# A change to a kernel

A Trainium2 kernel in Tile. Each change is traced through the code before it is run; then its result is given, and at the end why.

## The inputs

From the reference program:

~~~python
D_MODEL = 2048
BATCH = 1
SEQ = 256
DEPTH = 1
HEAD_DIM = 128
DIL_GROUPS = ((128, 1), (512, 4), (2048, 16))
HEADS_PER_DIL_GROUP = 4
N_HEADS_A = HEADS_PER_DIL_GROUP * len(DIL_GROUPS)
N_HEADS_B = 4
WIDTH_A = N_HEADS_A * HEAD_DIM
WIDTH_B = N_HEADS_B * HEAD_DIM
A_OUT = HEADS_PER_DIL_GROUP * HEAD_DIM
D_IN = 3 * WIDTH_A + 3 * WIDTH_B + 2 * D_MODEL
D_FF = 5632
CONV_WIDTH = 3
PLE_DIM = 256
BLOCK = 128
RMS_EPS = 1e-6
ALIBI_MAX = 8.0
N_Q_HEADS = 16
N_KV_HEADS = 2
HEAD_DIM_2 = 64
Q_PER_KV = N_Q_HEADS // N_KV_HEADS
WINDOW = 128
ATTN_WIDTH = N_Q_HEADS * HEAD_DIM_2
KV_WIDTH = N_KV_HEADS * HEAD_DIM_2
SSM_GROUP = 16
SSM_GROUPS = 32
SSM_WIDTH = SSM_GROUP * SSM_GROUPS
SSM_STATE = 64
DT_MIN = 0.001
DT_MAX = 0.1
IN_COLS = ATTN_WIDTH + 2 * KV_WIDTH + SSM_WIDTH + 2 * D_MODEL
NEG_BIG = -1e30
_drawn_inputs = setup_inputs
def setup_inputs(seed=0):
    out = dict(first_inputs(seed))
    for name, value in second_inputs(seed + 1).items():
        if name != "x":
            out[name + "_2"] = value
    return out
def setup_inputs(seed=0):
    import zlib
    import numpy as np
    out = dict(_drawn_inputs(seed))
    spreads = {}
    factors = {'conv_b': 6.741,
     'attn_norm_g_2': 8.0,
     'b_in_2': 8.0,
     'attn_sinks_2': 8.0,
     'ssm_a_re_2': 64.0,
     'ssm_a_im_2': 64.0,
     'ssm_log_dt_2': 64.0,
     'ssm_b_re_2': 64.0,
     'ssm_b_im_2': 64.0,
     'ssm_c_re_2': 64.0,
     'ssm_c_im_2': 64.0,
     'b_glu_2': 8.0,
     'ffn_norm_g_2': 5.733,
     'conv_b_2': 8.0,
     'final_norm_g_2': 7.775}
    for name, (base, spread) in spreads.items():
        noise = np.random.default_rng([zlib.crc32(name.encode()), seed]).standard_normal(out[name].shape)
        drawn = base * np.exp(spread * noise) if base else spread * noise
        out[name] = __import__('jax').numpy.asarray(drawn.astype(out[name].dtype))
    for name, factor in factors.items():
        out[name] = (out[name] * factor).astype(out[name].dtype)
    return out
~~~

## The kernel

This version passes the check below. Parts that the changes do not touch are left out, as marked.

~~~python
import math
from collections import deque
from contextlib import ExitStack
import numpy as np
import concourse.bass as bass
import concourse.tile as tile
from concourse import mybir
F32 = mybir.dt.float32
F32R = mybir.dt.float32r
BF16 = mybir.dt.bfloat16
I32 = mybir.dt.int32
AF = mybir.ActivationFunctionType
OP = mybir.AluOpType
AX = mybir.AxisListType
PSUM = bass.MemoryType.PSUM
D = 2048
DFF = 5632
EPS = 1e-6
BIG = 3e32
NB = DFF // 512
RAW_BUFS = 4
HL_BUFS = 4
LEAD = 3
T4_BUFS = 25
SLOW_BUDGET = 1.7
DEBT = 4.0
WARM = (4, 2, 3)
FIRST_SIZES = [1, 1, 2, 2, 2]
X_PIECES = {0: [0], 2: [1], 3: [2], 4: [3], 5: [4, 5], 6: [6, 7]}
BG_AT_ONCE = 2
def shape_constants():
    i = np.arange(128)
    d = (i[:, None] - i[None, :]).astype(np.float64)
    blocks = []
    for dil in (1, 4, 16):
        diag = np.where((d >= 0) & (d % dil == 0), d, BIG)
        off = d + 128
        off = np.where((off % dil == 0) & ((off <= 128) if dil == 1 else True), off, BIG)
        blocks += [off, diag]
    tri = (i[:, None] >= i[None, :]).astype(np.float64)
    ones = np.ones((128, 128))
    before = np.where(i[:, None] < i[None, :], 0.0, -1e30)
    neg = np.concatenate([before, np.zeros((128, 128)), before], 1)
    diag2 = np.where(d >= 0, d, BIG)
    off2 = np.where(d < 0, d + 128, BIG)
    par = np.zeros((128, 128))
    par[:, 0] = (i // 16) % 2 == 0
    par[:, 1] = (i // 16) % 2 == 1
    return np.concatenate(blocks + [tri, ones, neg, off2, diag2, np.eye(128), par], 1).astype(np.float32)
C_DIST, C_TRI, C_ONES, C_NEG, C_D2, C_ID, C_PAR = 0, 768, 896, 1024, 1408, 1664, 1792
SLOPES_1 = np.exp2(-8.0 * np.arange(1, 13, dtype=np.float32) / np.float32(12)).astype(np.float32)
SLOPES_2 = np.exp2(-8.0 * np.arange(1, 17, dtype=np.float32) / np.float32(16)).astype(np.float32)
def operand(x):
    return x[:, 0], x[:, 1], x
class Unit:
    def __init__(self, chunks, n, evac, pre=None, turned=False, mid=None, tail=0):
        self.mid, self.tail, self.kept = mid, tail, []
        self.chunks, self.n, self.evac, self.pre, self.turned = chunks, n, evac, pre, turned
        self.kh = 1024 // n if turned else 2
        self.banks = n // 128 if turned else 2
    def matmuls(self, nc, ps, ops, hi, lo, first, end, left):
        nk, n = len(ops), self.n
        if left < self.tail:
            self.kept.append((ops, hi, lo, first, end))
            for t in range(2 if end else 0):
                for x in self.kept:
                    self.products(nc, ps, *x, [(k, t) for k in range(len(x[0]))])
                if t == 0:
                    self.mid(ps)
            return
        order = [(k, t) for k in range(nk) for t in range(self.banks)]
        if end:
            order.sort(key=lambda kt: kt[1])
        half = len(order) // 2
        self.products(nc, ps, ops, hi, lo, first, end, order[:half])
        if self.mid and end:
            self.mid(ps)
        self.products(nc, ps, ops, hi, lo, first, end, order[half:])
    def products(self, nc, ps, ops, hi, lo, first, end, order):
        nk, n = len(ops), self.n
        for k, t in order:
            xh, xl, both = ops[k]
            s = slice(t * 128, t * 128 + 128)
            start, stop = first and k == 0, end and k == nk - 1
            if self.turned:
                nc.tensor.matmul(ps[t], hi[:, k, s], both, start=start, stop=False)
                nc.tensor.matmul(ps[t][:, 0:256], lo[:, k, s], xh, start=False, stop=stop)
            else:
                o = ps[t][:, :n]
                nc.tensor.matmul(o, xl[:, s], hi[:, k, :n], start=start, stop=False)
                nc.tensor.matmul(o, xh[:, s], hi[:, k, :n], start=False, stop=False)
                nc.tensor.matmul(o, xh[:, s], lo[:, k, :n], start=False, stop=stop)
class Prog:
    def __init__(self, tc, ctx, ins, out, tap=None):
        self.tc, self.nc, self.ins, self.out = tc, tc.nc, ins, out
        self.tap = tap or (lambda *a: None)
        pool = lambda name, bufs=1, **k: ctx.enter_context(tc.tile_pool(name=name, bufs=bufs, **k))
        self.p_raw = pool("raw", RAW_BUFS)
        self.p_hl = pool("hl", HL_BUFS)
        self.p_t4 = pool("t4", T4_BUFS)
        self.p_b16 = pool("b16", 2)
        self.p_row = pool("row", 2)
        self.p_sm = pool("sm", 4)
        self.p_c = pool("const", 1)
        self.p_acc = pool("acc", 4, space=PSUM)
        self.p_tp = pool("tp", 2, space=PSUM)
        self.p_ms = pool("ms", 2, space=PSUM)
        self.items = []
        self.fg = deque()
        self.bg = deque()
        self.slow = deque()
        self.born = {}
        self.hs = 0
        self.budget = SLOW_BUDGET
        self.XT = {}
        self.n = 0
        self.pre_dma = {}
    def name(self, s):
        self.n += 1
        return f"{s}_{self.n}"
    def t4(self, shape, dt=F32, name="t"):
        return self.p_t4.tile(shape, dt, name=self.name(name), tag="t4")
    def b16(self, shape, name="b"):
        return self.p_b16.tile(shape, F32, name=self.name(name), tag="b16")
    def sm(self, shape, name="s", dt=F32, bufs=4):
        return self.p_sm.tile(shape, dt, name=self.name(name), tag=f"sm{name}", bufs=bufs)
    def const(self, shape, name, dt=F32):
        return self.p_c.tile(shape, dt, name=name)
    def tp(self, shape):
        return self.p_tp.tile(shape, F32, name=self.name("tp"), tag="tp")
    def ms(self, shape):
        return self.p_ms.tile(shape, F32, name=self.name("ms"), tag="ms")
    def advance(self, q):
        while q:
            try:
                next(q[0])
                return
            except StopIteration:
                q.popleft()
    def job(self, gen):
        self.fg.append(gen)
        self.born[gen] = self.hs
    def charge(self, cost):
        self.budget -= cost
    def stage(self, q, job):
        try:
            self.charge(next(job) or 0)
        except StopIteration:
            q.remove(job)
    def step(self, moved):
        for _ in range(2 if len(self.fg) > 2 else 1):
# ... lines 152 to 165 left out
    def need(self, key):
        while key not in self.XT:
            if self.fg:
                self.advance(self.fg)
            else:
                assert self.bg or self.slow, f"nothing makes {key}"
                self.advance(self.bg or self.slow)
        return self.XT[key]
    def ahead(self, keys):
        moved = False
        for k in keys[self.hs:self.hs + 2]:
            if any(x not in self.XT for x in k):
                self.advance(self.fg)
                moved = True
        return moved
    def wait(self, *keys):
        while any(k not in self.XT for k in keys):
            yield
    def drain(self, q):
        while q:
            self.advance(q)
    def unit(self, w, k0, nk, n0, n, xt, evac, pre=None, sizes=None, turned=False, mid=None, tail=0):
        chunks, c = [], 0
        sizes = list(sizes or [])
        while c < nk:
            m = sizes.pop(0) if sizes else min(2048 // n if turned else 4, nk - c)
            chunks.append((w, k0 + c * 128, m, n0, n, [(xt, c + a) if isinstance(xt, str) else xt[c + a] for a in range(m)]))
            c += m
        self.items.append(Unit(chunks, n, evac, pre, turned, mid, tail))
    def call(self, fn):
        self.items.append(fn)
    def run(self, setup):
# ... lines 198 to 204 left out
        def dma(upto):
            while st["dma"] < min(upto, len(chunks)):
                i = st["dma"]
                w, k0, m, n0, n, _ = chunks[i][2]
                if i in self.pre_dma:
                    self.pre_dma[i]()
                kc = 2 * chunks[i][0].kh
                shape = [128, kc, 2048 // kc]
                raw = self.p_raw.tile(shape, F32, name=f"raw{i}", tag="raw")
                nc.sync.dma_start(raw[:, :m, :n], w[k0:k0 + m * 128, n0:n0 + n].rearrange("(k p) n -> p k n", p=128))
                raws[i] = raw
                st["dma"] += 1
        def split(upto):
            while st["half"] < min(upto, len(halves)):
# ... lines 219 to 223 left out
                hi = self.p_hl.tile([128, kh, 1024 // kh], F32R, name=f"hi{s}", tag="hi")
                lo = self.p_hl.tile([128, kh, 1024 // kh], F32R, name=f"lo{s}", tag="lo")
# ... lines 226 to 233 left out
        for u in self.items:
# ... lines 235 to 240 left out
            for i, c in enumerate(u.chunks):
                _, _, m, _, n, xt = c
                for h in range(0, m, u.kh):
                    ops = [self.need(x) for x in xt[h:h + u.kh]]
                    split(self.hs + 1)
                    if ps is None:
                        ps = [self.p_acc.tile([128, 512], F32, name=self.name("acc"), tag="acc")
# ... lines 248 to 262 left out
    def transpose(self, out, in_):
        n = in_.shape[0]
        self.nc.tensor.transpose(out, in_, self.ident[:n, :n])
    def cols(self, specs, ahead=2, wait=3):
        nc = self.nc
        pend = deque()
        for spec in list(specs) + [None] * ahead:
            if spec is not None:
                rows, dst = spec
                r = self.p_row.tile([128, 128], F32, name=self.name("rows"), tag="rows", bufs=3)
# ... lines 273 to 284 left out
    def row_bcast(self, vec):
        r = self.p_row.tile([128, 512], F32, name=self.name("gb"), tag="gb")
        n = vec.shape[-1]
        self.nc.gpsimd.dma_start(r[:, :n], bass.AP(tensor=vec.tensor, offset=vec.offset, ap=[[0, 128], [1, n]]))
        return r
    def split_to(self, dst, src):
        hi, lo = dst
        self.nc.scalar.activation(hi, src, AF.Copy)
        self.nc.vector.tensor_tensor(lo, src, hi.bitcast(F32), op=OP.subtract)
    def xt_job(self, name, kt0, X, gain=None, nk=4):
        nc = self.nc
        for a0 in range(0, nk, 2):
            m = min(2, nk - a0)
            ps = self.tp([128, 2, 256])
            for a in range(m):
                for t in range(2):
                    self.transpose(ps[:, a, t * 128:(t + 1) * 128], X[:, t, (a0 + a) * 128:(a0 + a + 1) * 128])
            xt = self.t4([128, 2, 2, 256], F32R, name)
            if gain is None:
                self.split_to((xt[:, :m, 0], xt[:, :m, 1]), ps[:, :m])
            else:
                for a in range(m):
                    k = kt0 + a0 + a
                    nc.scalar.activation(xt[:, a, 0], ps[:, a], AF.Copy, scale=gain[:, k:k + 1])
                for a in range(m):
                    k = kt0 + a0 + a
                    nc.vector.scalar_tensor_tensor(xt[:, a, 1], ps[:, a], gain[:, k:k + 1], xt[:, a, 0].bitcast(F32),
                                                   op0=OP.mult, op1=OP.subtract)
            for a in range(m):
                self.XT[name, kt0 + a0 + a] = operand(xt[:, a])
            yield
    def rstd_begin(self, ss):
        v = self.sm([128, 2], "v")
        self.nc.vector.tensor_reduce(v, ss[:, :, 0:3], axis=AX.X, op=OP.add)
        self.nc.vector.tensor_scalar(v, v, 0.5 / D, 0.5 * EPS, op0=OP.mult, op1=OP.add)
        return v
    def rstd(self, ss, v, name, urgent=True, cols=(0, 1)):
        nc = self.nc
        e = nc.vector if urgent else nc.gpsimd
        if len(cols) == 1:
            ss, v = ss[:, cols[0]:cols[0] + 1], v[:, cols[0]:cols[0] + 1]
        n = len(cols)
        nc.vector.scalar_tensor_tensor(v, ss[:, :, 3], 0.5 / D, v, op0=OP.mult, op1=OP.add)
        y = self.sm([128, n], "y", I32)
        e.tensor_scalar(y, v.bitcast(I32), -0.5, float(0x5F3759DF - (1 << 22) - (1 << 31)), op0=OP.mult, op1=OP.add)
        y = y.bitcast(F32)
        out = self.const([128, n], name)
        for it in range(3):
            t = self.sm([128, n], "nt")
            y2 = out if it == 2 else self.sm([128, n], "ny")
            if urgent:
                for c in [slice(c, c + 1) for c in range(n)]:
                    e.scalar_tensor_tensor(t[:, c], y[:, c], v[:, c], y[:, c], op0=OP.mult, op1=OP.mult)
                for c in [slice(c, c + 1) for c in range(n)]:
                    e.scalar_tensor_tensor(y2[:, c], t[:, c], -1.5, y[:, c], op0=OP.add, op1=OP.mult)
            else:
                e.tensor_tensor(t, y, y, op=OP.mult)
                e.tensor_tensor(t, t, v, op=OP.mult)
                e.tensor_scalar(t, t, -1.5, None, op0=OP.add)
                e.tensor_tensor(y2, t, y, op=OP.mult)
            y = y2
        return out
    def square(self, ss, t, j, x):
        junk = self.p_row.tile([128, 512], BF16, name=self.name("junk"), tag="junk", bufs=1)
        self.nc.scalar.activation(junk[:, :x.shape[-1]], x, AF.Square, accum_out=ss[:, t, j:j + 1])
    def rows(self, r):
        p = self.tp([128, 2, 128])
        for t in range(2):
            self.transpose(p[:, t], r[:, t:t + 1].to_broadcast([128, 128]))
        o = self.p_row.tile([128, 2, 128], F32, name=self.name("R"), tag="gb")
        self.nc.scalar.activation(o, p, AF.Copy)
        return o.rearrange("p t n -> p (t n)")[:, None, :].to_broadcast([128, 2, 256])
    def sum_parts(self, o, ps):
        for a in range(2):
            self.nc.scalar.activation(o[:, a], ps[a][:, 256:512], AF.Copy)
        for a in range(2):
            self.nc.vector.tensor_tensor(o[:, a], o[:, a], ps[a][:, 0:256], op=OP.add)
    def evac_scaled(self, ps, rstd, name):
        o = self.t4([128, 2, 512], name=name)
        for t in range(2):
            self.nc.scalar.activation(o[:, t, :], ps[t], AF.Copy, scale=rstd[:, t:t + 1])
        return o
def first_block(P):
    nc, I = P.nc, P.ins
    w_in = I["w_in"][0]
    S = {}
    C = I["shape_consts"]
    tok = lambda ap: ap.rearrange("(t p) n -> p t n", p=128)
    def setup():
        warm = P.t4([128, 2, 512], BF16, name="warm")
        nc.vector.memset(warm, 0.0)
        nc.scalar.preload_act_table_set("natural_log_exp_and_others")
        P.ident = P.const([128, 128], "ident")
        nc.sync.dma_start(P.ident, C[:, C_ID:C_ID + 128])
        def warm_up(n):
            p = P.ms([128, 512])
            for _ in range(n):
                nc.tensor.matmul(p, warm[:, 0, :128], warm[:, 1], start=True, stop=True)
        warm_up(WARM[0])
        S["x"] = P.b16([128, 2, D], "x")
        S["ss0"] = P.const([128, 2, 4], "ss0")
        P.g_mix = P.const([128, 16], "g_mix")
        r = P.p_row.tile([128, 128], F32, name=P.name("rows"), tag="rows", bufs=3)
        nc.sync.dma_start(r[:16], I["g_mix_pre"].rearrange("o (r c) -> (o r) c", c=128))
        p = P.tp([128, 16])
        P.transpose(p, r[:16])
        nc.vector.tensor_copy(P.g_mix, p)
        P.job(x_job())
        warm_up(WARM[1])
        def before_first():
            P.advance(P.fg)
            warm_up(WARM[2])
        P.items.insert(0, before_first)
    def load_x(dst, n0, n):
        nc.sync.dma_start(dst[:, :, n0:n0 + n], tok(I["x"][0])[:, :, n0:n0 + n])
    def x_piece(i):
        for j in X_PIECES[i]:
            load_x(S["x"], 256 * j, 256)
    P.pre_dma = {i: (lambda i=i: x_piece(i)) for i in X_PIECES}
    def x_job():
        for j in range(4):
            xj = S["x"][:, :, j * 512:(j + 1) * 512]
            yield from P.xt_job("u", 4 * j, xj, P.g_mix)
        for j in range(4):
            for t in range(2):
                P.square(S["ss0"], t, j, S["x"][:, t, j * 512:(j + 1) * 512])
            yield
        r = P.XT["rstd"] = P.rstd(S["ss0"], P.rstd_begin(S["ss0"]), "rstd0", urgent=False)
        P.XT["rstdq"] = P.const([128, 2], "rstdq")
        nc.vector.tensor_scalar(P.XT["rstdq"], r, 1.0 / math.sqrt(128.0), None, op0=OP.mult)
        yield
        S["cB"] = P.t4([128, 640], name="cB")
        nc.sync.dma_start(S["cB"], C[:, C_TRI:C_TRI + 640])
        S["cA"] = P.t4([128, 768], name="cA")
        nc.sync.dma_start(S["cA"], C[:, C_DIST:C_DIST + 768])
        P.slow.append(columns())
        yield
    def columns():
        rows = lambda ap: ap.rearrange("o (r c) -> (o r) c", c=128)
        P.g_ffn = P.const([128, 16], "g_ffn")
        P.cw1 = P.const([128, 4, 88], "cw1")
        cw = I["conv_w"][0].rearrange("w (r c) -> w r c", c=128)
        specs = [(rows(I["g_ffn_pre"]), P.g_ffn)] + [(cw[w], P.cw1[:, w]) for w in range(3)]
        specs.append((rows(I["conv_b"]), P.cw1[:, 3]))
        yield from P.cols(specs + second_columns(P))
        nc.vector.tensor_scalar(P.bq, P.bq, 0.125, None, op0=OP.mult)
    def alloc_heads(key, how):
        def go():
            S[key] = how()
        return go
    def rows(q):
        if ("R", q) not in S:
            S["R", q] = P.rows(P.need("rstdq" if q else "rstd"))
        return S["R", q]
    def qk(key, n0, q, sizes=None):
        def evac(ps, i):
            o = S[key][:, 2 * i:2 * i + 2]
            P.sum_parts(o, ps)
            def job():
                nc.vector.tensor_tensor(o, o, rows(q), op=OP.mult)
                if i:
                    P.XT[key] = True
                yield
            P.job(job())
        def both(ps):
            for i in range(2):
                evac(ps[2 * i:2 * i + 2], i)
        if sizes:
            P.unit(w_in, 0, 16, n0, 512, "u", both, sizes=sizes, turned=True)
        else:
            for i in range(2):
                P.unit(w_in, 0, 16, n0 + 256 * i, 256, "u", lambda ps, i=i: evac(ps, i), turned=True)
    def vv(key, n0):
        def evac(ps):
            for t in range(2):
                nc.scalar.activation(S[key][:, t], ps[t], AF.Copy, scale=P.need("rstd")[:, t:t + 1])
            P.XT[key] = True
        P.unit(w_in, 0, 16, n0, 512, "u", evac)
    def heads4(name):
        return P.t4([128, 4, 256], name=name)
    def stick(h):
        yield from P.wait("qb", "kb")
        q, k, cB = S["qb"], S["kb"], S["cB"]
        tri, ones, neg = cB[:, 0:128], cB[:, 128:256], cB[:, 256:640]
# ... lines 469 to 471 left out
        z = P.ms([128, 384])
        nc.tensor.matmul(z[:, 0:256], k[:, h, 0:128], q[:, h, :], start=True, stop=True)
        nc.tensor.matmul(z[:, 256:384], k[:, h, 128:256], q[:, h, 128:256], start=True, stop=True)
        buf = P.t4([128, 2, 384], name="stick")
# ... lines 476 to 491 left out
        yield
        yield from P.wait("vb")
        v = S["vb"]
        o = P.ms([128, 256])
# ... lines 496 to 502 left out
    def start_stick():
        P.bg.extend(stick(h) for h in range(4))
    def dilated(s, qt):
        yield from P.wait(*[f"{c}a{g}" for g in range(3) for c in "qkv"])
        nk = 1 + qt
        n = 3 * nk * 128
# ... lines 509 to 550 left out
    P.setup = setup
    for key, n0 in (("qb", 4608), ("kb", 5120)):
        P.call(alloc_heads(key, lambda key=key: heads4(key)))
# ... lines 554 to 558 left out
    def alloc_A():
        big = [P.b16([128, 4, 1024], "qkv") for _ in range(2)]
        for i, key in enumerate(A_keys):
            buf = big[i // 4][:, i % 4] if i < 8 else P.t4([128, 1024], name=key)
            S[key] = buf.rearrange("p (h t) -> p h t", h=2 if key[0] == "v" else 4)
# ... lines 564 to 566 left out
        n0 = {"q": 0, "k": 1536, "v": 3072}[key[0]] + 512 * g
# ... lines 568 to 570 left out
    def gate_unit(c, j):
        def evac(ps):
            gates[c, j] = P.evac_scaled(ps, P.need("rstd"), "g" + c)
        P.unit(w_in, 0, 16, 6144 + (2048 if c == "b" else 0) + 512 * j, 512, "u", evac)
    def branch(c, j):
        def pre():
            g = gates[c, j]
            nc.scalar.activation(g, g, AF.Sigmoid)
        def evac(ps):
            g = gates[c, j]
            for t in range(2):
                nc.vector.tensor_tensor(g[:, t], g[:, t], ps[t], op=OP.mult)
            if c == "b":
                ga = gates.pop(("a", j))
                nc.vector.tensor_tensor(ga, ga, g, op=OP.add)
                gates.pop(("b", j))
                P.job(P.xt_job("mix", 4 * j, ga))
# ... lines 588 to 598 left out
    def start_out():
        S["ss1"] = P.const([128, 2, 4], "ss1")
        S["ss2"] = P.const([128, 2, 4], "ss2")
        P.h = P.b16([128, 2, D], "h")
        for j in range(4):
            load_x(P.h, 512 * j, 512)
        pe = P.t4([128, 2, 256], name="p")
        nc.gpsimd.dma_start(pe, tok(I["p"][0, 0]))
        P.job(P.xt_job("p", 0, pe, nk=2))
    def out_unit(j):
        def pre():
            S["gb", j] = P.row_bcast(I["g_mix_post"][0, 512 * j:512 * (j + 1)])
# ... lines 611 to 626 left out
        P.unit(I["w_out"][0], 0, 16, 512 * j, 512, "mix", evac, pre)
    def normed(name, rstd, fs, gb, gain):
        def add(i):
            if i < 8:
                f, c = fs(i // 2), slice(256 * (i % 2), 256 * (i % 2) + 256)
                for t in range(2):
                    if i >= 6:
                        nc.vector.tensor_tensor(f[:, t, c], f[:, t, c], gb[:, c], op=OP.mult)
                    hi = P.h[:, t, 256 * i:256 * i + 256]
                    nc.vector.scalar_tensor_tensor(hi, f[:, t, c], rstd[:, t:t + 1], hi, op0=OP.mult, op1=OP.add)
        add(0)
        add(1)
        yield
        yield
        for j in range(4):
            for i, _ in enumerate(P.xt_job(name, 4 * j, P.h[:, :, j * 512:(j + 1) * 512], gain)):
                add(2 * j + i + 2)
                if i == 1 and gain is not None:
                    for t in range(2):
                        P.square(S["ss2"], t, j, P.h[:, t, j * 512:(j + 1) * 512])
                yield
    def norm_job(gb):
        yield from normed("h", S["rstd1"], lambda j: fgs[j], gb, P.g_ffn)
        fgs.clear()
        P.XT["rstd_f"] = P.rstd(S["ss2"], P.rstd_begin(S["ss2"]), "rstd2", urgent=False)
        yield
    P.e = {}
    def e_unit(j):
        def evac(ps):
            P.e[j] = P.t4([128, 2, 512], name="e")
            for t in range(2):
                nc.scalar.activation(P.e[j][:, t], ps[t], AF.Copy)
            P.charge(9)
        P.unit(I["w_ple_in"][0], 0, 2, 512 * j, 512, "p", evac, mid=(lambda ps: P.advance(P.fg)) if j % 2 else None)
# ... lines 661 to 665 left out
    def start_ffn():
        S["f"] = P.b16([128, 2, D], "f")
    def down(ps, j, first, last):
        f = S["f"][:, :, j * 512:(j + 1) * 512]
        for t in range(2):
            if first:
                nc.scalar.activation(f[:, t], ps[t], AF.Copy)
            else:
# ... lines 674 to 676 left out
        if last:
            gb = S.pop(("gb", j))
            if j == 2:
                S["v3"] = P.rstd_begin(S["ss3"])
            if j == 3:
                S["rstd3"] = P.rstd(S["ss3"], S["v3"], "rstd3")
# ... lines 683 to 688 left out
    P.call(lambda: S.__setitem__("ss3", P.const([128, 2, 4], "ss3")))
    ffn(P, I["w_up"][0], I["w_down"][0], "h", lambda: P.need("rstd_f"), lambda: P.cw1, AF.Gelu_apprx_tanh, True, down,
        lambda j: S.__setitem__(("gb", j), P.row_bcast(I["g_ffn_post"][0, 512 * j:512 * (j + 1)])),
        lambda: P.slow.append(P.ssm_params()))
    for j in range(2, 4):
        e_unit(j)
    P.ss_x2 = None
    def ple_unit(j):
        def evac(ps):
            if P.ss_x2 is None:
                P.ss_x2 = P.const([128, 2, 4], "ss4")
            g = P.t4([128, 2, 512], name="ple")
            hj = P.h[:, :, j * 512:(j + 1) * 512]
            e = P.e.pop(j)
            for t in range(2):
                nc.scalar.activation(g[:, t], ps[t], AF.Sigmoid)
                nc.vector.tensor_tensor(g[:, t], g[:, t], e[:, t], op=OP.mult)
                nc.vector.tensor_tensor(hj[:, t], hj[:, t], g[:, t], op=OP.add)
            def job():
                yield from P.xt_job("x2", 4 * j, hj, P.g_attn)
                for t in range(2):
                    P.square(P.ss_x2, t, j, hj[:, t])
                if j == 3:
                    P.XT["rstd_x2"] = P.rstd(P.ss_x2, P.rstd_begin(P.ss_x2), "rstd4", urgent=False)
                yield
            P.job(job())
        P.unit(I["w_ple_gate"][0], 0, 16, 512 * j, 512, "h2", evac)
    for j in range(4):
        ple_unit(j)
def ffn(P, w_up, w_down, xt, rstd, cw, gelu, conv_value, down, last_pre, before_last=None, last_how={}):
    nc = P.nc
    R = {}
    def rows():
        if not R:
            R[0] = P.rows(rstd())
        return R[0]
    def conv(src, dst, f):
        c = cw()
        for a in range(2):
            nc.scalar.activation(dst[:, a], src[:, a], AF.Identity, scale=c[:, 2, f + a:f + a + 1],
                                 bias=c[:, 3, f + a:f + a + 1])
        for a in range(2):
            for w, sh in ((1, 1), (0, 2)):
                nc.vector.scalar_tensor_tensor(dst[:, a, sh:], src[:, a, :256 - sh], c[:, w, f + a:f + a + 1],
                                               dst[:, a, sh:], op0=OP.mult, op1=OP.add)
    def features(ps):
        o = P.t4([128, 2, 2, 256], name="up")
        P.sum_parts(o[:, 0], ps)
        return o
    G = {}
    def gate_evac(b):
        def evac(ps):
            o = features(ps)
            def job():
                src, dst = o[:, 0], o[:, 1]
                nc.vector.tensor_tensor(src, src, rows(), op=OP.mult)
                conv(src, dst, 2 * b)
                yield
                nc.scalar.activation(dst, dst, gelu)
                G[b] = dst
            P.job(job())
        return evac
    def value_evac(b):
        def evac(ps):
            o = features(ps)
            def job():
                g = G.pop(b)
                v = o[:, 0]
                nc.vector.tensor_tensor(v, v, rows(), op=OP.mult)
                if conv_value:
                    conv(v, o[:, 1], 44 + 2 * b)
                    v = o[:, 1]
                    yield
                nc.vector.tensor_tensor(g, g, v, op=OP.mult)
                t = P.t4([128, 2, 2, 256], F32R, "gt")
                P.split_to((t[:, :, 0], t[:, :, 1]), g)
                for a in range(2):
                    P.XT[xt + "g", 2 * b + a] = operand(t[:, a])
                yield
            P.job(job())
        return evac
    def ups(b):
        cols = (0, DFF) if conv_value else (DFF, 0)
        if b == 0:
            P.unit(w_up, 0, 16, cols[0], 512, xt, lambda ps: [gate_evac(i)(ps[2 * i:2 * i + 2]) for i in range(2)], turned=True)
        for i in (2 * b, 2 * b + 1):
            if b:
                P.unit(w_up, 0, 16, cols[0] + 256 * i, 256, xt, gate_evac(i), turned=True)
            P.unit(w_up, 0, 16, cols[1] + 256 * i, 256, xt, value_evac(i), turned=True)
    def downs(b0, b1):
        for j in range(4):
            P.unit(w_down, b0 * 512, 4 * (b1 - b0), 512 * j, 512,
                   [(xt + "g", 4 * b0 + k) for k in range(4 * (b1 - b0))],
                   lambda ps, j=j: down(ps, j, b0 == 0, b1 == NB),
                   (lambda j=j: last_pre(j)) if b1 == NB else None,
                   **(last_how if b1 == NB and j == 3 else {}))
# ... lines 785 to 799 left out
    nc, I = P.nc, P.ins
    rows = lambda ap: ap.rearrange("o (r c) -> (o r) c", c=128)
    P.g_attn = P.const([128, 16], "g_attn")
    P.g_ffn2 = P.const([128, 16], "g_ffn2")
    P.cw2 = P.const([128, 4, 44], "cw2")
    P.bq = P.const([128, 8], "bq")
    P.bu = P.const([128, 4], "bu")
    P.bk = P.const([128, 2], "bk")
    P.dskip = P.const([128, 4], "dskip")
# ... lines 809 to 812 left out
    P.sinks = P.const([128, 16], "sinks")
    P.bv = P.const([128, 128], "bv")
    for dst, src in ((P.sinks, I["attn_sinks_2"][0]), (P.bv, b[0, 1152:1280])):
        nc.gpsimd.dma_start(dst, bass.AP(tensor=src.tensor, offset=src.offset, ap=[[0, 128], [1, src.shape[0]]]))
# ... lines 817 to 820 left out
def second_block(P):
    nc, I = P.nc, P.ins
    w_in, b_in = I["w_in_2"][0], I["b_in_2"][0]
    S = {}
    C = I["shape_consts"]
    rstd = lambda: P.need("rstd_x2")
    def ssm_params():
        w = P.t4([128, 64, 16], name="ssmw")
        n_used = [0]
        def col():
            n_used[0] += 1
            return w[:, n_used[0] - 1]
# ... lines 833 to 840 left out
        L = P.t4([128, 1024], name="Lbc")
# ... lines 842 to 848 left out
        r = P.p_row.tile([128, 128], F32, name=P.name("rows"), tag="rows", bufs=3)
# ... lines 850 to 876 left out
        PW = S["PW"] = tab[:, 0:512].rearrange("p (r i j) -> p r i j", r=2, i=16)
        AR = S["AR"] = tab[:, 512:832].rearrange("p (c l h r i) -> p c l h r i", c=2, l=5, h=2, r=2)
# ... lines 879 to 898 left out
        BP = P.t4([128, 2, 16, 32], name="BP")
# ... lines 900 to 911 left out
        BT = S["BT"] = P.t4([128, 2, 4, 128], name="BT")
# ... lines 913 to 918 left out
        CP = P.t4([128, 2, 4, 2, 64], name="CP")
# ... lines 920 to 922 left out
        CT = S["CT"] = P.t4([128, 2, 4, 128], name="CT")
# ... lines 924 to 931 left out
        def cmul(o, a, b, tmp):
            (orr, oi), (xr, xi), (yr, yi) = o, a, b
            tt(tmp[0], xr, yr, OP.mult)
            tt(tmp[1], xi, yi, OP.mult)
            tt(tmp[2], xr, yi, OP.mult)
            tt(tmp[3], xi, yr, OP.mult)
            tt(orr, tmp[0], tmp[1], OP.subtract)
            tt(oi, tmp[2], tmp[3], OP.add)
# ... lines 940 to 959 left out
    P.ssm_params = ssm_params
    def ssm():
        yield from P.wait("ssm", "uT")
        uT, BT, CT, PW, AR = S["uT"], S["BT"], S["CT"], S["PW"], S["AR"]
        tt = lambda o, a, b, op: nc.vector.tensor_tensor(o, a, b, op=op)
        X = P.b16([128, 2, 8, 16, 16], "xs")
        def inputs(hf, i0):
            ps = [P.tp([128, 2, 256]) for _ in range(2)]
            for ri in range(2):
                for a in range(2):
                    kt, sub = 2 * hf + (i0 + a) // 4, (i0 + a) % 4
                    rows = slice(32 * sub, 32 * sub + 32)
                    nc.tensor.matmul(ps[a][:, ri], BT[rows, ri, kt], uT[rows, kt], start=True, stop=True)
            for a in range(2):
                nc.scalar.activation(X[:, :, i0 + a].rearrange("p r j b -> p r (j b)"), ps[a], AF.Copy)
        def outputs(hf, q):
            kt = 2 * hf + q
            p = P.tp([128, 256])
            for sub in range(4):
                o = p[32 * sub:32 * sub + 32]
                for ri in range(2):
                    nc.tensor.matmul(o, CT[:, ri, kt, 32 * sub:32 * sub + 32],
                                     X[:, ri, 4 * q + sub].rearrange("p j b -> p (j b)"), start=ri == 0, stop=ri == 1)
            nc.vector.scalar_tensor_tensor(uT[:, kt], uT[:, kt], P.dskip[:, kt:kt + 1], p, op0=OP.mult, op1=OP.add)
        def level(hf, lev, src, dst):
            n = src.shape[-1]
            A = [AR[:, c, lev, hf, :, :, None].to_broadcast([128, 2, 8, n]) for c in range(2)]
            v = [z[:, :16 * n].rearrange("p (r i b) -> p r i b", r=2, i=8) for z in (m, m2)]
            tt(v[0], A[0], src, OP.mult)
            tt(v[1], A[1], src, OP.mult)
            yield 0.5
            tt(dst, dst, v[0], OP.add)
            for ri in range(2):
                tt(dst[:, ri], dst[:, ri], v[1][:, 1 - ri], OP.add)
            yield 0.6
        def across(hf, i0):
            sh = [128, 4, 15, 15]
            v = [z[:, :900].rearrange("p (i j b) -> p i j b", i=4, j=15) for z in (m, m2)]
            c = [X[:, ri, i0:i0 + 4, 15:16, 0:15].to_broadcast(sh) for ri in range(2)]
            a = [PW[:, ri, 8 * hf + i0:8 * hf + i0 + 4, 0:15, None].to_broadcast(sh) for ri in range(2)]
            x = [X[:, ri, i0:i0 + 4, 0:15, 1:16] for ri in range(2)]
            for ro, ra, rc, op in ((0, 0, 0, OP.add), (0, 1, 1, OP.subtract), (1, 0, 1, OP.add), (1, 1, 0, OP.add)):
                z = v[ra]
                tt(z, a[ra], c[rc], OP.mult)
                yield 1.0
                tt(x[ro], x[ro], z, op)
                yield 1.0
# ... lines 1007 to 1042 left out
        yield
    def features(ps, key, dst, scale, bias, by_step=False):
        tk = P.evac_scaled(ps, rstd(), "tk")
        def job():
            for a0 in (0, 2):
                pt = P.tp([128, 2, 256])
                for a in range(2):
                    for t in range(2):
                        P.transpose(pt[:, a, t * 128:(t + 1) * 128], tk[:, t, (a0 + a) * 128:(a0 + a + 1) * 128])
                for a in range(2):
                    k = a0 + a
                    o, i = dst()[:, k], pt[:, a]
                    if by_step:
                        o, i = o.rearrange("p (j b) -> p b j", j=16), i.rearrange("p (b j) -> p b j", b=16)
                    nc.scalar.activation(o, i, AF.Identity, scale=scale, bias=bias(k))
                yield
            P.XT[key] = True
        P.job(job())
    def proj(n0, n, evac, pre=None):
        P.unit(w_in, 0, 16, n0, n, "x2", evac, pre)
    def alloc(key, shape):
        def go():
            S[key] = P.t4(shape, name=key)
        P.call(go)
# ... lines 1067 to 1077 left out
        def job():
            pt = P.tp([128, 2, 256])
            for g in range(2):
                for t in range(2):
                    P.transpose(pt[:, g, t * 128:(t + 1) * 128], tk[:, t, g].rearrange("p d e -> p (d e)"))
            for g in range(2):
                nc.scalar.activation(S["kd"][:, g], pt[:, g], AF.Identity, bias=P.bk[:, g:g + 1])
            P.XT["kd"] = True
            yield
        P.job(job())
    def alloc_kv():
        t = P.t4([128, 1024], name="kv")
        S["v"] = t[:, 256:512]
        S["kd"] = t[:, 512:1024].rearrange("p (a n) -> p a n", a=2)
        S["d2"] = t[:, 0:256]
        nc.gpsimd.dma_start(S["d2"], C[:, C_D2:C_D2 + 256])
    P.call(alloc_kv)
    proj(1024, 256, kv_evac)
    def window(g, hq, qt):
        yield from P.wait("kd", f"q{g}")
        nk = 1 + qt
        w = nk * 128
# ... lines 1100 to 1164 left out
        P.call(lambda g=g: P.bg.extend(window(g, hq, qt) for hq in range(2) for qt in range(2)))
    gates = {}
    def gate_unit(c, j):
        n0 = {"a": 1792, "s": 3840}[c] + 512 * j
        def pre():
            S["gb", c, j] = P.row_bcast(b_in[n0:n0 + 512])
        def evac(ps):
            gb = S.pop(("gb", c, j))
            o = gates[c, j] = P.t4([128, 2, 512], name="g" + c)
            for t in range(2):
                nc.vector.scalar_tensor_tensor(o[:, t], ps[t], rstd()[:, t:t + 1], gb, op0=OP.mult, op1=OP.add)
            P.charge(1.3)
        proj(n0, 512, evac, pre)
    def branch(c, j):
        def pre():
            g = gates[c, j]
            nc.scalar.activation(g, g, AF.Sigmoid)
        def evac(ps):
            g = gates[c, j]
            for t in range(2):
                nc.vector.tensor_tensor(g[:, t], g[:, t], ps[t], op=OP.mult)
            if c == "s":
                ga = gates.pop(("a", j))
                nc.vector.tensor_tensor(ga, ga, g, op=OP.add)
                gates.pop((c, j))
                P.job(P.xt_job("mg", 4 * j, ga))
        w, nk, xt = {"a": (I["w_branch_attn_2"][0], 8, "at"), "s": (I["w_branch_ssm_2"][0], 4, "sg")}[c]
        P.unit(w, 0, nk, 512 * j, 512, xt, evac, pre)
    def glu_unit(i):
        def evac(ps):
            gb = S["bglu"][:, 512 * i:512 * i + 512]
            o = P.t4([128, 2, 512], name="glu")
            for t in range(2):
                nc.vector.tensor_tensor(o[:, t], ps[t], gb, op=OP.add)
            if i == 0:
                S["glu"] = o
            else:
                nc.scalar.activation(o, o, AF.Sigmoid)
                nc.vector.tensor_tensor(S["glu"], S["glu"], o, op=OP.mult)
                P.job(P.xt_job("sg", 0, S.pop("glu")))
        P.unit(I["w_glu_2"][0], 0, 4, 512 * i, 512, "ys", evac)
    def load_bglu():
        S["bglu"] = P.t4([128, 1024], name="bglu")
        v = I["b_glu_2"][0]
        nc.gpsimd.dma_start(S["bglu"], bass.AP(tensor=v.tensor, offset=v.offset, ap=[[0, 128], [1, 1024]]))
    for c in "as":
        for j in range(4):
# ... lines 1212 to 1218 left out
    for j in range(4):
        branch("s", j)
    S["ss"] = None
    def out_unit(j):
        def evac(ps):
            if S["ss"] is None:
                S["ss"] = P.const([128, 2, 4], "ss5")
            hj = P.h[:, :, j * 512:(j + 1) * 512]
            for t in range(2):
                nc.vector.tensor_tensor(hj[:, t], hj[:, t], ps[t], op=OP.add)
            def job():
                yield from P.xt_job("hx", 4 * j, hj, P.g_ffn2)
                for t in range(2):
                    P.square(S["ss"], t, j, hj[:, t])
                if j == 3:
                    P.XT["rstd_hx"] = P.rstd(S["ss"], P.rstd_begin(S["ss"]), "rstd5", urgent=False)
                yield
            P.job(job())
        P.unit(I["w_out_2"][0], 0, 16, 512 * j, 512, "mg", evac)
    for j in range(4):
        out_unit(j)
    def down(ps, j, first, last):
        hj = P.h[:, :, j * 512:(j + 1) * 512]
        if first and j == 0:
            S["ss6"] = P.const([128, 2, 4], "ss6")
        if last and j == 3:
            final(ps, 1)
            return
        for t in range(2):
            nc.vector.tensor_tensor(hj[:, t], hj[:, t], ps[t], op=OP.add)
            if last:
                P.square(S["ss6"], t, j, hj[:, t])
        if last:
            gb = S.pop(("gb", "final", j))
            if j == 2:
                S["v6"] = P.rstd_begin(S["ss6"])
            for t in range(2):
                nc.vector.tensor_tensor(hj[:, t], hj[:, t], gb, op=OP.mult)
    def final(ps, t):
        h = P.h[:, t]
        nc.vector.tensor_tensor(h[:, 1536:], h[:, 1536:], ps[t], op=OP.add)
        P.square(S["ss6"], t, 3, h[:, 1536:])
        r = P.rstd(S["ss6"], S["v6"], f"rstd6{t}", cols=(t,))
        for j in (0, 1, 3, 2):
            hj = h[:, j * 512:(j + 1) * 512]
# ... lines 1264 to 1273 left out
def two_pi_parts():
    rest, parts = 2 * math.pi, []
    for bits in (11, 11, 11):
        e = math.floor(math.log2(rest))
        q = 2.0 ** (e - bits + 1)
        p = math.floor(rest / q) * q
        parts.append(p)
        rest -= p
    return parts + [float(np.float32(rest))]
_INS = ['x', 'p', 'g_mix_pre', 'w_in', 'w_branch_a', 'w_branch_b', 'w_out', 'g_mix_post', 'g_ffn_pre', 'w_up',
# ... lines 1284 to 1287 left out
def body(tc, ins, out):
    with ExitStack() as ctx:
        P = Prog(tc, ctx, ins, out)
        ctx.enter_context(tc.manual_schedule())
        first_block(P)
        second_block(P)
        P.run(P.setup)
def kernel(**inputs):
# ... lines 1296 to 1301 left out
    for name, a in data.items():
        arrays[f"in_{name}_dram"] = a
        ins[name] = nc.dram_tensor(f"in_{name}_dram", a.shape, mybir.dt.from_np(a.dtype), kind="ExternalInput").ap()
    out = nc.dram_tensor("out_0_dram", (1, 256, D), F32, kind="ExternalOutput").ap()
# ... lines 1306 to 1310 left out
~~~

## The check

Each version is built for the chip and then run in the instruction-level simulator with its race detector on. The run must end, and the outputs must be finite and agree with the reference within bounds. A version can fail by a data race, a semaphore race, a deadlock, NaN or inf, wrong values, a read of memory that it has not written, or a refusal by the build. The simulator fills memory that was never written with NaN and refuses most reads of bytes that still belong to an earlier tile. Tile gives a tile its slot at its first write; tiles of one tag take their slots in the order in which the code first writes them, while other ready work may be reordered; a deadlock over slots is found when the kernel is built.

## Change 1, to the kernel above

~~~diff
--- before.py
+++ after.py
@@ -25,8 +25,8 @@
 SLOW_BUDGET = 1.7
 DEBT = 4.0
 WARM = (4, 2, 3)
-FIRST_SIZES = [1, 1, 2, 2, 2]
-X_PIECES = {0: [0], 2: [1], 3: [2], 4: [3], 5: [4, 5], 6: [6, 7]}
+FIRST_SIZES = [1, 1, 2, 2, 2, 2, 2, 2, 2]
+X_PIECES = {3: [2], 4: [3], 5: [4], 6: [5], 7: [6], 8: [7]}
 BG_AT_ONCE = 2
 def shape_constants():
     i = np.arange(128)
@@ -71,25 +71,29 @@
         order = [(k, t) for k in range(nk) for t in range(self.banks)]
         if end:
             order.sort(key=lambda kt: kt[1])
-        half = len(order) // 2
+        half = 0 if self.turned else len(order) // 2
         self.products(nc, ps, ops, hi, lo, first, end, order[:half])
         if self.mid and end:
             self.mid(ps)
         self.products(nc, ps, ops, hi, lo, first, end, order[half:])
     def products(self, nc, ps, ops, hi, lo, first, end, order):
         nk, n = len(ops), self.n
+        if self.turned:
+            for k, t in order:
+                s = slice(t * 128, t * 128 + 128)
+                nc.tensor.matmul(ps[t], hi[:, k, s], ops[k][2], start=first and k == 0, stop=False)
+            for k, t in order:
+                s = slice(t * 128, t * 128 + 128)
+                nc.tensor.matmul(ps[t][:, 0:256], lo[:, k, s], ops[k][0], start=False, stop=end and k == nk - 1)
+            return
         for k, t in order:
-            xh, xl, both = ops[k]
+            xh, xl, _ = ops[k]
             s = slice(t * 128, t * 128 + 128)
             start, stop = first and k == 0, end and k == nk - 1
-            if self.turned:
-                nc.tensor.matmul(ps[t], hi[:, k, s], both, start=start, stop=False)
-                nc.tensor.matmul(ps[t][:, 0:256], lo[:, k, s], xh, start=False, stop=stop)
-            else:
-                o = ps[t][:, :n]
-                nc.tensor.matmul(o, xl[:, s], hi[:, k, :n], start=start, stop=False)
-                nc.tensor.matmul(o, xh[:, s], hi[:, k, :n], start=False, stop=False)
-                nc.tensor.matmul(o, xh[:, s], lo[:, k, :n], start=False, stop=stop)
+            o = ps[t][:, :n]
+            nc.tensor.matmul(o, xl[:, s], hi[:, k, :n], start=start, stop=False)
+            nc.tensor.matmul(o, xh[:, s], hi[:, k, :n], start=False, stop=False)
+            nc.tensor.matmul(o, xh[:, s], lo[:, k, :n], start=False, stop=stop)
 class Prog:
     def __init__(self, tc, ctx, ins, out, tap=None):
         self.tc, self.nc, self.ins, self.out = tc, tc.nc, ins, out
@@ -318,31 +322,20 @@
         self.nc.vector.tensor_reduce(v, ss[:, :, 0:3], axis=AX.X, op=OP.add)
         self.nc.vector.tensor_scalar(v, v, 0.5 / D, 0.5 * EPS, op0=OP.mult, op1=OP.add)
         return v
-    def rstd(self, ss, v, name, urgent=True, cols=(0, 1)):
+    def rstd(self, ss, v, name, cols=(0, 1)):
         nc = self.nc
-        e = nc.vector if urgent else nc.gpsimd
         if len(cols) == 1:
             ss, v = ss[:, cols[0]:cols[0] + 1], v[:, cols[0]:cols[0] + 1]
         n = len(cols)
         nc.vector.scalar_tensor_tensor(v, ss[:, :, 3], 0.5 / D, v, op0=OP.mult, op1=OP.add)
-        y = self.sm([128, n], "y", I32)
-        e.tensor_scalar(y, v.bitcast(I32), -0.5, float(0x5F3759DF - (1 << 22) - (1 << 31)), op0=OP.mult, op1=OP.add)
-        y = y.bitcast(F32)
+        y = self.sm([128, n], "y")
+        nc.gpsimd.tensor_scalar(y, v, 2.0, -0.5, op0=OP.mult, op1=OP.pow)
+        t = self.sm([128, n], "nt")
         out = self.const([128, n], name)
-        for it in range(3):
-            t = self.sm([128, n], "nt")
-            y2 = out if it == 2 else self.sm([128, n], "ny")
-            if urgent:
-                for c in [slice(c, c + 1) for c in range(n)]:
-                    e.scalar_tensor_tensor(t[:, c], y[:, c], v[:, c], y[:, c], op0=OP.mult, op1=OP.mult)
-                for c in [slice(c, c + 1) for c in range(n)]:
-                    e.scalar_tensor_tensor(y2[:, c], t[:, c], -1.5, y[:, c], op0=OP.add, op1=OP.mult)
-            else:
-                e.tensor_tensor(t, y, y, op=OP.mult)
-                e.tensor_tensor(t, t, v, op=OP.mult)
-                e.tensor_scalar(t, t, -1.5, None, op0=OP.add)
-                e.tensor_tensor(y2, t, y, op=OP.mult)
-            y = y2
+        for c in [slice(c, c + 1) for c in range(n)]:
+            nc.vector.scalar_tensor_tensor(t[:, c], y[:, c], v[:, c], y[:, c], op0=OP.mult, op1=OP.mult)
+        nc.vector.tensor_scalar(t, t, -1.0, 1.5, op0=OP.mult, op1=OP.add)
+        nc.vector.tensor_tensor(out, t, y, op=OP.mult)
         return out
     def square(self, ss, t, j, x):
         junk = self.p_row.tile([128, 512], BF16, name=self.name("junk"), tag="junk", bufs=1)
@@ -373,19 +366,21 @@
     def setup():
         warm = P.t4([128, 2, 512], BF16, name="warm")
         nc.vector.memset(warm, 0.0)
-        nc.scalar.preload_act_table_set("natural_log_exp_and_others")
         P.ident = P.const([128, 128], "ident")
         nc.sync.dma_start(P.ident, C[:, C_ID:C_ID + 128])
+        S["x"] = P.b16([128, 2, D], "x")
+        load_x(S["x"], 0, 256, nc.scalar)
+        r = P.p_row.tile([128, 128], F32, name=P.name("rows"), tag="rows", bufs=3)
+        nc.scalar.dma_start(r[:16], I["g_mix_pre"].rearrange("o (r c) -> (o r) c", c=128))
+        load_x(S["x"], 256, 256, nc.scalar)
+        nc.scalar.preload_act_table_set("natural_log_exp_and_others")
         def warm_up(n):
             p = P.ms([128, 512])
             for _ in range(n):
                 nc.tensor.matmul(p, warm[:, 0, :128], warm[:, 1], start=True, stop=True)
         warm_up(WARM[0])
-        S["x"] = P.b16([128, 2, D], "x")
         S["ss0"] = P.const([128, 2, 4], "ss0")
         P.g_mix = P.const([128, 16], "g_mix")
-        r = P.p_row.tile([128, 128], F32, name=P.name("rows"), tag="rows", bufs=3)
-        nc.sync.dma_start(r[:16], I["g_mix_pre"].rearrange("o (r c) -> (o r) c", c=128))
         p = P.tp([128, 16])
         P.transpose(p, r[:16])
         nc.vector.tensor_copy(P.g_mix, p)
@@ -395,8 +390,8 @@
             P.advance(P.fg)
             warm_up(WARM[2])
         P.items.insert(0, before_first)
-    def load_x(dst, n0, n):
-        nc.sync.dma_start(dst[:, :, n0:n0 + n], tok(I["x"][0])[:, :, n0:n0 + n])
+    def load_x(dst, n0, n, e=nc.sync):
+        e.dma_start(dst[:, :, n0:n0 + n], tok(I["x"][0])[:, :, n0:n0 + n])
     def x_piece(i):
         for j in X_PIECES[i]:
             load_x(S["x"], 256 * j, 256)
@@ -404,12 +399,19 @@
     def x_job():
         for j in range(4):
             xj = S["x"][:, :, j * 512:(j + 1) * 512]
-            yield from P.xt_job("u", 4 * j, xj, P.g_mix)
+            if j == 0:
+                for a in range(2):
+                    for _ in P.xt_job("u", a, xj[:, :, a * 128:(a + 1) * 128], P.g_mix, nk=1):
+                        pass
+                yield
+                yield from P.xt_job("u", 2, xj[:, :, 256:512], P.g_mix, nk=2)
+            else:
+                yield from P.xt_job("u", 4 * j, xj, P.g_mix)
         for j in range(4):
             for t in range(2):
                 P.square(S["ss0"], t, j, S["x"][:, t, j * 512:(j + 1) * 512])
             yield
-        r = P.XT["rstd"] = P.rstd(S["ss0"], P.rstd_begin(S["ss0"]), "rstd0", urgent=False)
+        r = P.XT["rstd"] = P.rstd(S["ss0"], P.rstd_begin(S["ss0"]), "rstd0")
         P.XT["rstdq"] = P.const([128, 2], "rstdq")
         nc.vector.tensor_scalar(P.XT["rstdq"], r, 1.0 / math.sqrt(128.0), None, op0=OP.mult)
         yield
@@ -648,7 +650,7 @@
     def norm_job(gb):
         yield from normed("h", S["rstd1"], lambda j: fgs[j], gb, P.g_ffn)
         fgs.clear()
-        P.XT["rstd_f"] = P.rstd(S["ss2"], P.rstd_begin(S["ss2"]), "rstd2", urgent=False)
+        P.XT["rstd_f"] = P.rstd(S["ss2"], P.rstd_begin(S["ss2"]), "rstd2")
         yield
     P.e = {}
     def e_unit(j):
@@ -709,7 +711,7 @@
                 for t in range(2):
                     P.square(P.ss_x2, t, j, hj[:, t])
                 if j == 3:
-                    P.XT["rstd_x2"] = P.rstd(P.ss_x2, P.rstd_begin(P.ss_x2), "rstd4", urgent=False)
+                    P.XT["rstd_x2"] = P.rstd(P.ss_x2, P.rstd_begin(P.ss_x2), "rstd4")
                 yield
             P.job(job())
         P.unit(I["w_ple_gate"][0], 0, 16, 512 * j, 512, "h2", evac)
@@ -1231,7 +1233,7 @@
                 for t in range(2):
                     P.square(S["ss"], t, j, hj[:, t])
                 if j == 3:
-                    P.XT["rstd_hx"] = P.rstd(S["ss"], P.rstd_begin(S["ss"]), "rstd5", urgent=False)
+                    P.XT["rstd_hx"] = P.rstd(S["ss"], P.rstd_begin(S["ss"]), "rstd5")
                 yield
             P.job(job())
         P.unit(I["w_out_2"][0], 0, 16, 512 * j, 512, "mg", evac)
~~~

### Trace

**1. Hunks in order.**
- `FIRST_SIZES` and `X_PIECES`: nine first chunks, and x pieces tied to chunks 3 to 8. Touches the raw tag and the b16 tile x.
- `matmuls`/`products`: turned units issue all hi products, then all lo products. Touches the acc banks.
- `rstd`: a gpsimd `pow` plus one Newton step replaces the integer trick. Touches tags smy and smnt; smny is gone.
- `setup`: x pieces 0 and 1 and the gain rows move to the scalar queue, and the table preload follows them.
- `load_x`: an engine parameter is added.
- `x_job`: k tiles 0 and 1 go in separate tiles, adding one t4 and one tp tile.
- Four callers drop `urgent=False`.

**2. Do the sizes cover K?** 1+1+7·2 = 16 k tiles. The chunks hold k0, k1, k2-3, k4-5, k6-7, k8-9, k10-11, k12-13 and k14-15. With n=512 turned, `kh = 1024 // n` = 2, so each chunk is one half and there are 9 halves. The old list gave 1,1,2,2,2,4,4, which is 1+1+1+1+1+2+2 = 9 halves. Half numbering, and everything keyed by `hs`, is therefore unchanged. Each raw tile holds 4 k slices of 512, so m=2 fits.

**3. Is every x piece written before its first read?** Piece i is columns 256i to 256i+255, or k tiles 2i and 2i+1. Pieces 0 and 1 are loaded in `setup`, before `P.job(x_job())`. Piece 2 precedes chunk 3 (k4-5), piece 5 precedes chunk 6 (k10-11), and piece 7 precedes chunk 8 (k14-15). Pieces 0 to 7 each appear once. Could `x_job` overtake them? One advance handles one piece. `before_first` takes piece 0. At one advance per half, half h reads piece h+1, whose DMA precedes chunk h+2. For h=0, piece 1 is already loaded. For h=3, piece 4 needs chunk 5. For h=6, piece 7 needs chunk 8. This needs a DMA lead of two chunks. The old table needed the same two chunks at h=3 (piece 4, chunk 5). At later halves the new table is stricter in chunk numbers, since the old chunk 5 brought pieces 4 and 5 together. The bodies of `step` and `run` are left out; `RAW_BUFS = 4` and `LEAD = 3` are consistent with a lead of three, but the call is not printed. This stays a residual risk.

**4. Can the sync queue form a circle?** Raw chunk 7 waits for the raw slot of chunk 3, freed by split 3. Split 3 needs raw 3 and a hi/lo slot, and the fourth of `HL_BUFS = 4` is free. Raw 8 needs split 4, which takes the slot that matmul 0 frees. Matmul 0 needs piece 0, which is now on the scalar queue with nothing ahead of it. The chain runs backward in index only, so it ends.

**5. Split first tiles.** For a=0: X is `xj[:, :, 0:128]`, nk=1, m=1, k=0, key ("u",0). For a=1: X is columns 128:256, and the gain column is 1. Then kt0=2 with X `xj[:, :, 256:512]` gives k 2 and 3. The transposes fill `ps[:, 0]`, both writes go to `xt[:, 0]`, and `operand(xt[:, 0])` is read. The unwritten `xt[:, 1]` and `ps[:, 1]` are read by nobody. The generators are exhausted by the `for _` loop, so both keys exist before the first `yield`, as with the old first step.

**6. Does the extra t4 tile starve the tag?** The u operands now hold 9 of `T4_BUFS = 25` slots, where they held 8, until the last w_in unit. A visible part of the count near the gates is: u 9, up to 5 gates, cA 1, the ninth A key 1, making 16. The branch operands and the stick and dilated temporaries come on top. Their allocations are partly left out, so the peak cannot be formed. The last gate tile is written after the last matmul that reads u, which eases that moment. No cycle is shown, but neither is spare room.

**7. PSUM groups in turned units.** Take first, nk=2, banks=4, order (0,0),(0,1)...(1,3). The hi pass starts banks 0 to 3 at k=0 with `start=True` over all 512 columns, and k=1 accumulates. The lo pass adds into columns 0:256. Does any start follow a product of its own bank? Only hi at k=0 has start, and it comes first in each bank, so no partial sum is lost. The Trainium skill's PSUM page says that a first_mm clears bits over the whole bank; each `ps[t]` is its own full-bank tile. In the end case the sort by t leaves k ascending within each t, so stop falls on the last lo product of the bank. With m=1, k=0 carries both roles. Columns 256:512 are in no product with stop, just as in the passing kernel, where only the lo product on columns 0:256 carried stop; that page says the last flag has no effect on hardware. Queue order keeps matmuls in order.

**8. `half = 0` for turned.** The first call has an empty order and emits nothing; the second has all of it. A printed `mid` exists only for `e_unit`, which is not turned, so its split and its unpacking `xh, xl, _` stay equivalent.

**9. The arithmetic of `rstd`.** v = 0.5(ms+eps). The new y = (2v)^-0.5 = 1/sqrt(ms+eps), positive. t = y·v·y = 0.5, then -t+1.5 = 1, and out = y. The sign is right, and a small error in pow shrinks quadratically. v is at least 0.5·eps, so there is no NaN. With `cols=(t,)`, n=1 and v is sliced, so shapes agree. The order v on vector, y on gpsimd, t on vector crosses engines, and Tile adds the waits for those tracked tiles. All are SBUF fp32, so the GpSimd ban on PSUM is not touched. Whether GpSimd takes `OP.pow` in a tensor_scalar, the Trainium skill does not say.

**10. Scalar queue changes.** `load_x` is a closure defined before `P.run` calls `setup`, so the name resolves. A plain DMA issued from ACT is an HWDGE DMA, legal by the Trainium skill's DMA page. It completes out of order with its neighbours, but the readers are the transposes of x and `r[:16]` and the `P.square` calls on x, ordered by tracked writes. The preload after the DMA issues precedes every activation. `start_out` still uses the sync default.

**11. Weighing.** No printed line yields a fault. The riskiest new access is the transpose of x piece h+1 against its DMA before chunk h+2; `X_PIECES` with `RAW_BUFS = 4` makes its closure probable, though the deciding call is unseen. Next come slot starvation of t4 with one more long-lived tile, then the builder's view of pow. The forecast is a pass.

Verdict before the run: it passes the check (chance of passing: 80 in 100).

### Result

The version was refused by the build.

~~~text
AssertionError: tensor_scalar on nc.gpsimd: op0=mult and op1=pow must each be one of bypass, add, subtract, mult, max, min, is_equal, is_gt, is_ge, is_le, is_lt, the Pool engine's TENSOR_SCALAR op set (neuron-cc: NCC_IXCG966 "Instruction engine check failed (Pool)"; a bit-vector op pair is a Vector-engine-only form there, NCC_IBIR766). not_equal and the bit-vector ops run on nc.vector.tensor_scalar; divide, pow, mod and abs_max on neither engine's tensor_scalar
  line 157, in step: self.stage(self.fg, self.fg[0])
  line 151, in stage: self.charge(next(job) or 0)
  line 414, in x_job: r = P.XT["rstd"] = P.rstd(S["ss0"], P.rstd_begin(S["ss0"]), "rstd0")
  line 332, in rstd: nc.gpsimd.tensor_scalar(y, v, 2.0, -0.5, op0=OP.mult, op1=OP.pow)
~~~

## Trying a fix

The build refuses `nc.gpsimd.tensor_scalar(y, v, 2.0, -0.5, op0=OP.mult, op1=OP.pow)`: Pool's TENSOR_SCALAR takes `mult`, but not `pow`. The change added this line in place of the integer seed; `x_job` reaches it first, for `rstd0`. The message also bars `pow` from Vector's tensor_scalar, so moving the line there cures nothing. All callers share this one line, and no other printed line uses `OP.pow`. A repair has to supply 1/sqrt(2v) from `mult` and `add` and enough Newton steps, since the bit seed is off by up to about 3.4 percent and one step leaves about 0.17 percent. The change's Newton form keeps the sign, so the seed must be positive: the old constant without `(1 << 31)`. Repairing inside `rstd` keeps the single path without `urgent`.

~~~diff
--- before.py
+++ after.py
@@ -329,12 +329,15 @@
         n = len(cols)
         nc.vector.scalar_tensor_tensor(v, ss[:, :, 3], 0.5 / D, v, op0=OP.mult, op1=OP.add)
-        y = self.sm([128, n], "y")
-        nc.gpsimd.tensor_scalar(y, v, 2.0, -0.5, op0=OP.mult, op1=OP.pow)
+        y = self.sm([128, n], "y", I32)
+        nc.gpsimd.tensor_scalar(y, v.bitcast(I32), -0.5, float(0x5F3759DF - (1 << 22)), op0=OP.mult, op1=OP.add)
+        y = y.bitcast(F32)
         t = self.sm([128, n], "nt")
         out = self.const([128, n], name)
-        for c in [slice(c, c + 1) for c in range(n)]:
-            nc.vector.scalar_tensor_tensor(t[:, c], y[:, c], v[:, c], y[:, c], op0=OP.mult, op1=OP.mult)
-        nc.vector.tensor_scalar(t, t, -1.0, 1.5, op0=OP.mult, op1=OP.add)
-        nc.vector.tensor_tensor(out, t, y, op=OP.mult)
+        for _ in range(3):
+            for c in [slice(c, c + 1) for c in range(n)]:
+                nc.vector.scalar_tensor_tensor(t[:, c], y[:, c], v[:, c], y[:, c], op0=OP.mult, op1=OP.mult)
+            nc.vector.tensor_scalar(t, t, -1.0, 1.5, op0=OP.mult, op1=OP.add)
+            nc.vector.tensor_tensor(out, t, y, op=OP.mult)
+            y = out
         return out
     def square(self, ss, t, j, x):
~~~

The seed now uses the `mult` and `add` pair that the passing kernel ran on GpSimd. Three steps take 3.4 percent error to roughly 2e-3, 5e-6 and fp32 rounding, all positive. `out` is rewritten elementwise in place, with tracked accesses and no new tile. The build stopped early, so later faults may be hidden: the ninth long-lived u tile among 25 t4 slots is the main risk. The x loads were probably already ordered. A pass is likelier than not. Chance of passing: 77 in 100.

The patched version passed the check.

The pass confirms that no `pow` is left to refuse and that the values stay within bounds; the patched version was not run on a chip. The patch cures the fault for the check. It gives up the single Newton step and the `pow` seed, and keeps one path without `urgent` and every other hunk. The run does not show whether fewer steps would do, nor does it test any hunk alone. No other printed line needs the same repair. The text before the run says that a repair has to supply the value from `mult` and `add` with Newton steps; that is too strict. The Trainium skill's page on ScalarE also gives VectorE's reciprocal followed by a `Sqrt` ACTIVATE, which was not tried here.

## Why change 1 failed

`nc.gpsimd.tensor_scalar` takes a fixed set of ops, and the build tests each op of the pair against that set, whatever the values and the memory are. The set comes from the build's message. Before the change, these lines were protected because their inverse square root used only `OP.mult` and `OP.add` in `tensor_scalar`, on a bitcast seed and in the Newton steps.

On a chip. The build refuses this version, so no program exists and nothing reaches a chip.

The trace in hindsight. Step 9 checked the sign, the range of v, the shapes and the memory of the `pow` line, but left the legality of the op open, and step 11 ranked that question last. Step 11's "No printed line yields a fault" is false: the `pow` line is the fault.

The printed code gave a warning. The removed lines reached an inverse square root on either engine by an integer seed and three Newton steps of mult and add. That is a long detour if one `pow` instruction were legal. It was a sign and not a proof, but enough to rank this new op above the x pieces of step 3.

Step 6's count of 9 slots, where there were 8, holds: four calls of two tiles each made 8, and the split of the first pair adds one. The counts of steps 2 and 5 also hold. The patched version keeps the new x pieces and the extra t4 tile and passes the check, so the risks left open in steps 3 and 6 did not come about in it.

To carry over. When a change brings in an ALU op that its engine's instruction has not used in the passing code, check that op against that engine's op set for that instruction. `pow` in a `tensor_scalar` is refused on both gpsimd and vector, so correct arithmetic and correct memory do not close the question.
